# A change to a kernel

A Trainium2 kernel in Tile for eight cores. Each change is traced through the code before it is run; then its result is given, and at the end why.

## The inputs

From the reference program:

~~~python
D_MODEL = 2048
BATCH = 1
SEQ = 256
DEPTH = 2
N_META = 16
EPS = 1e-6
NEG = -1e30
ATT_BLOCK = 128
SWA_HEADS = 16
SWA_KV_HEADS = 4
SWA_HEAD_DIM = 64
SWA_WINDOW = 128
MLA_HEADS = 16
MLA_Q_RANK = 512
MLA_KV_RANK = 256
MLA_NOPE_DIM = 64
MLA_ROPE_DIM = 32
MLA_V_DIM = 64
ROPE_THETA = 10000.0
REC_EXPAND = 128
REC_HEADS = D_MODEL // REC_EXPAND
REC_VDIM = D_MODEL // REC_HEADS
REC_CHUNK = 64
D_FF = 5632
CONV_WIDTH = 3
N_ATT_LAYERS = (DEPTH + 1) // 2
N_REC_LAYERS = DEPTH // 2
SWA_Q = SWA_HEADS * SWA_HEAD_DIM
SWA_KV = SWA_KV_HEADS * SWA_HEAD_DIM
ATT_IN = SWA_Q + 2 * SWA_KV + MLA_Q_RANK + MLA_KV_RANK + MLA_ROPE_DIM
ATT_OUT = SWA_Q + MLA_HEADS * MLA_V_DIM
REC_K = REC_HEADS * REC_EXPAND
REC_V = REC_HEADS * REC_VDIM
REC_IN = 2 * REC_K + 2 * REC_V
kernel_name = 'hybrid_swa_mla_hgrn2_convffn_meta'
_drawn_inputs = setup_float32
def setup_float32(seed: int = 0) -> dict:
    key = jax.random.key(0)
    ks = jax.random.split(key, 24)
    f32 = jnp.float32
    def w(k, shape, fan_in):
        return jax.random.normal(k, shape, f32) * (fan_in ** -0.5)
    def gain(k, shape):
        return 1.0 + 0.02 * jax.random.normal(k, shape, f32)
    NA, NR = N_ATT_LAYERS, N_REC_LAYERS
    return {
        'x': jax.random.normal(ks[0], (BATCH, SEQ, D_MODEL), f32),
        'meta_tokens': jax.random.normal(ks[1], (N_META, D_MODEL), f32),
        'mix_norm': gain(ks[2], (DEPTH, D_MODEL)),
        'ffn_norm': gain(ks[3], (DEPTH, D_MODEL)),
        'final_norm': gain(ks[4], (D_MODEL,)),
        'att_w_in': w(ks[5], (NA, D_MODEL, ATT_IN), D_MODEL),
        'att_sinks': 0.5 * jax.random.normal(ks[6], (NA, SWA_HEADS), f32),
        'mla_q_norm': gain(ks[7], (NA, MLA_Q_RANK)),
        'mla_w_uq': w(ks[8], (NA, MLA_Q_RANK, MLA_HEADS * (MLA_NOPE_DIM + MLA_ROPE_DIM)), MLA_Q_RANK),
        'mla_kv_norm': gain(ks[9], (NA, MLA_KV_RANK)),
        'mla_w_ukv': w(ks[10], (NA, MLA_KV_RANK, MLA_HEADS * (MLA_NOPE_DIM + MLA_V_DIM)), MLA_KV_RANK),
        'att_w_out': w(ks[11], (NA, ATT_OUT, D_MODEL), ATT_OUT),
        'rec_w_in': w(ks[12], (NR, D_MODEL, REC_IN), D_MODEL),
        'rec_lower_bounds': jax.random.normal(ks[13], (NR, REC_K), f32),
        'rec_out_norm': gain(ks[14], (NR, REC_VDIM)),
        'rec_w_out': w(ks[15], (NR, REC_V, D_MODEL), REC_V),
        'ffn_w_up': w(ks[16], (DEPTH, D_MODEL, D_FF), D_MODEL),
        'ffn_w_gate': w(ks[17], (DEPTH, D_MODEL, D_FF), D_MODEL),
        'ffn_conv_w': w(ks[18], (DEPTH, CONV_WIDTH, D_FF), CONV_WIDTH),
        'ffn_conv_b': 0.01 * jax.random.normal(ks[19], (DEPTH, D_FF), f32),
        'ffn_w_down': w(ks[20], (DEPTH, D_FF, D_MODEL), D_FF),
    }
def setup_float32(seed=0):
    import zlib
    import numpy as np
    out = dict(_drawn_inputs(seed))
    spreads = {}
    factors = {'mix_norm': 3.524,
     'final_norm': 8.204,
     'att_sinks': 64.0,
     'mla_q_norm': 8.0,
     'mla_kv_norm': 8.0,
     'rec_out_norm': 18.172,
     'ffn_conv_b': 39.971,
     'ffn_norm': 8.0}
    for name, (base, spread) in spreads.items():
        noise = np.random.default_rng([zlib.crc32(name.encode()), seed]).standard_normal(out[name].shape)
        drawn = base * np.exp(spread * noise) if base else spread * noise
        out[name] = jnp.asarray(drawn.astype(out[name].dtype))
    for name, factor in factors.items():
        out[name] = (out[name] * factor).astype(out[name].dtype)
    return out
def setup_inputs():
    return {k: jnp.asarray(v).astype(jnp.bfloat16) for k, v in setup_float32(0).items()}
~~~

## The kernel

This version passes the check below. Parts that the changes do not touch are left out, as marked.

~~~python
import numpy as np
import ml_dtypes
import concourse.bass as bass
from concourse import mybir
A = mybir.AluOpType
F = mybir.ActivationFunctionType
X = mybir.AxisListType.X
BF, F16, F32, I32 = mybir.dt.bfloat16, mybir.dt.float16, mybir.dt.float32, mybir.dt.int32
CORES = ("core_a", "core_b", "hbm")
EPS = 1e-6
D = 2048
HALVES = ((0, 144, ((0, 72), (72, 72))), (144, 128, ((144, 128),)))
KT = ((0, 72), (72, 72), (144, 128))
YS = 16.0
AS = 64.0
WARM = 44
EBUFS = 9
# ... lines 18 to 39 left out
def _consts16():
# ... lines 41 to 52 left out
    for nm, m in (("swa", swa), ("mla", mla)):
# ... lines 54 to 60 left out
    lv = [s == t]
# ... lines 62 to 83 left out
def kernel(tc, ins, outs):
    nc = tc.nc
    V, S, P, T = nc.vector, nc.scalar, nc.gpsimd, nc.tensor
# ... lines 87 to 90 left out
    pp = persist.__enter__()
# ... lines 92 to 97 left out
    pz = tc.sbuf_pool(name="s1p", bufs=1)
    pz_ = pz
    pz = pz.__enter__()
    def mm():
        return pm.tile([128, 512], F32, name="mm", tag="mm")
    def tp(dt=F32):
        return pt.tile([128, 512 if dt == F32 else 1024], dt, name="tp", tag="tp")
    wdmas = []
# ... lines 106 to 112 stand in the diff
                mybir.DependencyInfo(mybir.DependencyClass.Sync, mybir.DependencyReason.DATA),
                reason="keep the DMA queues shallow for the exchanges",
            )
        wdmas.append(d)
        return d
    def queue_after(ins, other):
        tc.add_manual_dep(
            ins.ins, other.ins.name,
# ... lines 121 to 127 stand in the diff
    rot, selm = _consts32()
    dA, dB = nc.inline_tensor(a16, name="c16a"), nc.inline_tensor(b16, name="c16b")
    dR, dS = nc.inline_tensor(rot, name="crot"), nc.inline_tensor(selm, name="csel")
    dbf = nc.inline_tensor(np.eye(128).astype(ml_dtypes.bfloat16), name="cbf")
    xA = pz.tile([72, 2, 256], BF, name="xA")
# ... lines 133 to 140 stand in the diff
    sel = pe.tile([24, 256], F32, name="sel")
    lraw = pe.tile([128, 1], BF, name="lraw")
    sraw = pe.tile([128, 2], BF, name="sraw")
    wuq_raw = pe.tile([128, 4, 192], BF, name="wuq_raw")
    wukv = pe.tile([128, 2, 256], BF, name="wukv")
    cwraw = pe.tile([8, 704], BF, name="cwraw")
    oraw = pp.tile([128, 1], BF, name="oraw")
    la = nc.scalar.dma_start
# ... lines 149 to 173 stand in the diff
    C16 = {n: t16a[:, o:o + w] for n, (o, w) in oa.items()} | {n: t16b[:, o:o + w] for n, (o, w) in ob.items()}
    id16 = C16["ident"]
    onesb = pp.tile([128, 128], BF, name="onesb")
    warm = pz.tile([128, 128], BF, name="warm")
    P.memset(warm[:], 0.0)
    wps = mm()
    for _ in range(WARM):
# ... lines 181 to 189 left out
    eps1, epsy, clamp, eps2, lnsc = (cst[:, k:k + 1] for k in range(5))
    gains = pp.tile([128, 2, 5], F32, name="gains")
    gsc = pp.tile([128, 2, 5], F32, name="gsc")
    gps = tp(BF)
    for c in range(2):
        T.transpose(gps[:, 8 * c:8 * c + 5], graw[:, 128 * c:128 * c + 128], identb[0:5, 0:5])
        V.tensor_copy(gains[:, c, :], gps[:, 8 * c:8 * c + 5])
    V.tensor_scalar(gsc[:], gains[:], 1.0 / YS, None, A.mult)
    lgain = pe.tile([128, 1], F32, name="lgain")
    sink = pe.tile([128, 2], F32, name="sink")
# ... lines 200 to 206 stand in the diff
        V.tensor_copy(lgain[0:96, :], lraw[0:96, :])
        V.tensor_copy(sink[:], sraw[:])
        V.tensor_scalar(nsink[:], sraw[:], -1.0, None, A.mult)
    def mla_weights():
        for h in range(2):
            P.tensor_copy(wuq[:, :, h, 0:96], wuq_raw[:, :, 96 * h:96 * h + 96])
            P.tensor_copy(wuq[:, :, h, 96:112], wuq_raw[:, :, 96 * h + 80:96 * h + 96])
            P.tensor_copy(wuq[:, :, h, 112:128], wuq_raw[:, :, 96 * h + 64:96 * h + 80])
            P.tensor_copy(wukk[:, :, 64 * h:64 * h + 64], wukv[:, :, 128 * h:128 * h + 64])
    def late_consts():
        V.tensor_copy(ogain[:], oraw[:])
        ps = tp(BF)
        for j in range(6):
            m = 128 if j < 5 else 64
            T.transpose(ps[0:m, 8 * j:8 * j + 8], cwraw[:, 128 * j:128 * j + m], identb[0:8, 0:8])
        V.tensor_copy(cw[:, 0:5, :], ps[:, 0:40].rearrange("p (j r) -> p j r", j=5))
        V.tensor_copy(cw[0:64, 5, :], ps[0:64, 40:48])
    N = [h[1] for h in HALVES]
# ... lines 225 to 230 left out
    ssg = [[lssg[i][0:8, :]] + [sh(pp, [8, N[i]], F32, f"ssg{i}_{k}") for k in range(1, 5)] for i in range(2)]
    hg = [sh(pp, [128, 8, 2, N[i]], F16, f"hg{i}") for i in range(2)]
    og = [[sh(pp, [128, 8, N[i]], F16, f"og{i}_{k}") for k in range(2)] for i in range(2)]
    actg = [[sh(pp, [128, 8 if j < 5 else 4, N[i]], F16, f"act{i}_{j}") for j in range(6)] for i in range(2)]
    zd = [[sh(pe, [128, 8, N[i]], F16, f"zd{i}_{k}") for k in range(3)] for i in range(2)]
    latg = [sh(pe, [128, 6, N[i]], F16, f"latg{i}") for i in range(2)]
    hs = [pp.tile([128, 2, N[i]], F32, name=f"hs{i}") for i in range(2)]
    NSEM = 62
    with tc.collective(replica_groups=G, shared_outs=[t[:] for t in shared], sems=NSEM) as cc:
        nsem = [0]
        def send(dst, src, acq, **how):
            sem = cc.sems[nsem[0]]
            nsem[0] += 1
            inc = cc.remote_dma_broadcast_einops(dst, src, remote_sem=sem, **how)
            cc.wait_inc(sem, inc, acquire=[acq[:]])
# ... lines 246 to 248 left out
        def rows_to_rstd(i, g8, scale, eps, name, lo=0):
            n = N[i] - lo
            ps = tp()
            T.matmul(ps[:, 0:n], ones32[:], g8[:, lo:], start=True, stop=True)
            r = pp.tile([128, n], F32, name=name, tag=f"rstd{i}", bufs=2)
            rms(r[:], ps[:, 0:n], scale, eps)
            return r
# ... lines 256 to 262 left out
        def send_ss(pool, i, sq, k, lo=0):
            n = N[i] - lo
            ps = tp()
            for c in range(2):
                T.matmul(ps[0:1, 0:n], onesb[:, 0:1], sq[:, c, :], start=c == 0, stop=c == 1)
            row = pool.tile([1, n], F32, name="ssrow", tag=f"ssrow{i}", bufs=2)
            V.tensor_copy(row[:], ps[0:1, 0:n])
            send(ssg[i][k][:, lo:], row[:], ssg[i][k], repeat="R p t -> S (R p) t")
        s1st = {}
        def s1a(i):
            t0, n, tiles = HALVES[i]
            ps = tp(BF)
            pv = ps[:, 0:2 * n].rearrange("p (c t) -> p c t", c=2)
            for c in range(2):
                for k, (q0, qn) in enumerate(tiles):
                    src = xA[:, k, 128 * c:128 * c + 128] if i == 0 else xB[:, 128 * c:128 * c + 128]
# ... lines 279 to 283 left out
            sq = pz.tile([128, 2, n], BF, name=f"sq1{i}")
            S.activation(sq[:], pv, F.Square)
            s1st[i] = h1, sq
        def s1b(i):
            t0, n, tiles = HALVES[i]
            h1, sq = s1st[i]
            zq = pz.tile([128, 8, n], F16, name=f"zq{i}")
            zkv = pz.tile([128, 8, n], F16, name=f"zkv{i}")
            zl = pz.tile([128, 6, n], F16, name=f"zl{i}")
            zr = pz.tile([128, n], F16, name=f"zr{i}")
            def group(lts, evict):
                ps = mm()
                for k, lt in enumerate(lts):
                    for c in range(2):
                        T.matmul(ps[:, k * n:k * n + n], lt(c), h1[:, c, :], start=c == 0, stop=c == 1)
                evict(ps[:, 0:len(lts) * n].rearrange("p (k t) -> p k t", t=n))
            def lat(a):
                o, w = (512, 4) if a < 4 else (1024, 2)
                return lambda c: w1[c][:, o + a % 4:o + 128 * w:w]
            group([lat(a) for a in range(0, 3)], lambda p: V.tensor_copy(zl[:, 0:3, :], p))
            group([lat(a) for a in range(3, 6)], lambda p: S.copy(zl[:, 3:6, :], p))
            ps = tp()
            for c in range(2):
# ... lines 307 to 316 stand in the diff
                def ev(p, j0=j0):
                    for s2 in range(2):
                        dst = zkv[:].rearrange("p (j s) t -> p j s t", s=2)[:, j0:j0 + 2, s2, :]
                        (S.copy if s2 else V.tensor_copy)(dst, p)
                group([lambda c, j=j: wkv[c][:, 128 * j:128 * j + 128] for j in range(j0, j0 + 2)], ev)
            send(zd[i][1][:], zkv[:], zd[i][1][:], rearrange="R p S t -> S p R t")
            send(zd[i][2][96:128], zr[96:128, :], zd[i][2][96:128], repeat="R p t -> S p R t")
            yield
            for g, (a, b) in enumerate(((0, 3), (3, 6), (6, 8))):
                group([lambda c, k=k: w1q[c][:, 128 * k:128 * k + 128] for k in range(a, b)],
                      lambda p, a=a, b=b, g=g: lastev.append((S.copy if g % 2 else V.tensor_copy)(zq[:, a:b, :], p)))
            send(zd[i][0][:], zq[:], zd[i][0][:], rearrange="R p S t -> S p R t")
            yield
        def residual(i, pss, scale, gi, ssk, lo=0):
# ... lines 331 to 339 left out
            sq = pp.tile([128, 2, n], BF, name="sq", tag=f"sq{i}")
# ... lines 341 to 345 left out
        def ship(i, y, lo=0):
            send(hview(i, lo).rearrange("p r c t -> p r (c t)"), y[:].rearrange("p c t -> p (c t)"), hg[i][:],
                 repeat="R p f -> S p R f")
        def proj(i, w, srcs, gi, ssk, lo=0):
            n = N[i] - lo
            pss = [mm(), mm()]
            for z0 in (0, 8):
# ... lines 353 to 377 stand in the diff
            for j in range(5):
                for k in range(2):
                    wload(wdn[l][j][:, 4 * k:4 * k + 4, :], dv[4 * k:4 * k + 4, 128 * j:128 * j + 128, :].rearrange("r p n -> p r n"))
            dl = dv[:, 640:704, :].rearrange("r (a p) n -> a r p n", a=4)
            for a in range(4):
                ld(out=wdn[l][5][:, a, :], in_=dl[a])
        abuf = [pp.tile([128, 274], F16, name=f"abuf{j}") for j in range(6)]
        for j in range(6):
            P.memset(abuf[j][:, 0:2], 0.0)
        def ffn_up(l, i, ssk):
            lo = 14 if l == 1 and i == 0 else 0
            t0, nl = HALVES[i][0] + lo, N[i] - lo
# ... lines 390 to 399 stand in the diff
                        T.matmul(dst, wf(k), hv[:, k // 2, k % 2, la:], start=k == 0, stop=k == 15)
                if j < 5:
                    def col(s_):
                        if j < 2:
                            return lambda k: wa[l][k // 8][:, k % 8, s_, 128 * j:128 * j + 128]
                        o = 512 * s_ + 128 * (j - 2)
                        return lambda k: wb[l][k // 4][:, k % 4, o:o + 128]
                    gate, up = ps[:, 0:nl], ps[:, 256:256 + n]
                    run(gate, col(1))
                    run(up, col(0), la)
                else:
# ... lines 411 to 452 stand in the diff
        V.memset(lsel[0:64, 0:1], 1.0)
        V.memset(lsel[64:96, 1:2], 1.0)
        everything = {mybir.EngineType.PE, mybir.EngineType.Activation, mybir.EngineType.DVE, mybir.EngineType.Pool}
        order = tc.manual_schedule(engines=everything)
        order.__enter__()
# ... lines 458 to 462 left out
        km = [pe.tile([128, 272], F16, name=f"km{h}") for h in range(2)]
        def redsum(dst, src, rows, lhsT):
            for r in range(8):
# ... lines 466 to 473 stand in the diff
            lsq = pe.tile([128, n], BF, name=f"lsq{i}")
            cg = pe.tile([128, n], F16, name=f"cg{i}")
# ... lines 476 to 481 stand in the diff
            V.tensor_tensor(kvT[:, t0:t0 + n], pskv[:, 0:n], rstd[:], A.mult)
            yield
            ps = tp()
            T.matmul(ps[0:2, 0:n], lsel[0:96, :], lsq[0:96, :], start=True, stop=True)
            row = pe.tile([2, n], F32, name=f"lrow{i}")
            V.tensor_copy(row[:], ps[0:2, 0:n])
            send(lssg[i][8:24, :], row[:], lssg[i][8:24, :], repeat="R p t -> S (R p) t")
# ... lines 489 to 515 left out
        def attend(i, nm, lhs, rhs, vals, sinks, o):
            t0, n, tiles = HALVES[i]
            nk = t0 + n
            qn = tiles[0][1]
# ... lines 520 to 524 left out
            nm_ = pe.tile([128, 4], F32, name="nm" + u)
            for a in range(2):
                ps = mm()
                if i == 0:
                    pv = ps[0:72, 0:288].rearrange("p (h k) -> p h k", h=2)
                    ent = [(a, h, pv[:, h, :], C16["big"][0:72, 0:72], mask[0:72, 144 * a:144 * a + 144]) for h in range(2)]
                    red, dst = pv, nm_[0:72, 2 * a:2 * a + 2]
                else:
                    ent = [(0, a, ps[:, 0:272], C16["big"], mask)]
                    red, dst = ps[:, 0:272], nm_[:, a:a + 1]
# ... lines 535 to 545 left out
            Pt = pt_.tile([128, 2 * 2 * 144], F16, name="P" + u)
# ... lines 547 to 588 left out
        def s3_swa(i):
            yield from attend(i, "swa",
                   lambda h, q0, qn: qs[i][h][:, q0:q0 + qn],
                   lambda h, nk: kvT[0:64, 0:nk],
                   lambda h, kt, kn: vs[0:kn, kt, :], True, osb[i][0])
            send(og[i][0][:], osb[i][0][:], og[i][0][:], repeat="R p t -> S p R t")
            yield
        def s3_lat(i):
# ... lines 597 to 602 stand in the diff
            ln = pe.tile([128, 2, n], F32, name=f"ln{i}")
            S.activation(ln[:], ps[:, 0:2 * n].rearrange("p (s t) -> p s t", s=2), F.Ln, bias=eps2)
            fq = pe.tile([128, n], F32, name=f"fq{i}")
            rk = pe.tile([128, n], F32, name=f"rk{i}")
            S.activation(fq[:], ln[:, 0, :], F.Exp, scale=-0.5, bias=lnsc)
            S.activation(rk[:], ln[:, 1, :], F.Exp, scale=-0.5)
            V.tensor_tensor(fq[64:128, :], fq[64:128, :], rott[64:128, t0:t0 + n], A.mult)
            ps = tp()
            for k, (q0, _) in enumerate(tiles):
# ... lines 612 to 631 stand in the diff
                V.tensor_tensor(km[h][0:64, t0:t0 + n], pk[64 * h:64 * h + 64, 0:n], rk[64 * h:64 * h + 64, :], A.mult)
            for k in range(c):
                S.mul(vm[0:qn, 2 * i + k, :], pk[0:qn, 256 + 128 * k:384 + 128 * k], y[0:qn, k:k + 1])
            yield
        def s3_mla(i):
            yield from attend(i, "mla",
                   lambda h, q0, qn: qm[i][h][:, q0:q0 + qn],
                   lambda h, nk: km[h][:, 0:nk],
                   lambda h, kt, kn: vm[0:kn, kt, 64 * h:64 * h + 64], False, osb[i][1])
            send(og[i][1][:], osb[i][1][:], og[i][1][:], repeat="R p t -> S p R t")
            yield
        gens = {f"{nm}{i}": f(i) for nm, f in (("S", s2), ("W", s3_swa), ("L", s3_lat), ("M", s3_mla)) for i in range(2)}
        def att_proj(i):
            return proj(i, wout, [(k, og[i][k // 8][:, k % 8, :]) for k in range(16)], 2, 1)
# ... lines 646 to 691 stand in the diff
        pr = recp.__enter__()
        ffn_load_down(0)
        wri = [pr.tile([128, 16, 256], BF, name=f"wri{s_}") for s_ in range(4)]
        rw = ins["rec_w_in"][0].rearrange("(c p) (s n) -> s p c n", p=128, s=4)
# ... lines 696 to 709 stand in the diff
        k16 = [pr.tile([128, 2, N[i]], F16, name=f"k16_{i}") for i in range(2)]
        bs = [pr.tile([128, 2, N[i]], F32, name=f"bs{i}") for i in range(2)]
        iT = [pr.tile([128, 2, N[i]], F16, name=f"iT{i}") for i in range(2)]
        sgg = [pr.tile([128, 2, N[i]], F16, name=f"sgg{i}") for i in range(2)]
        am = [pr.tile([128, 2, 128], F16, name=f"am{i}") for i in range(2)]
        for i in range(2):
            P.memset(am[i][:], 0.0)
        kA = pr.tile([128, 2, 144], F16, name="kA")
        vr = pr.tile([128, 2, 3, 128], F16, name="vr")
        lev = C16["lev"].rearrange("p (l o t) -> p l o t", l=6, o=1)
        def rec_in(i, ssk):
            n = N[i]
            for s_ in (1, 0, 2, 3):
                ps = mm()
                for h in range(2):
                    for k in range(16):
                        T.matmul(ps[:, h * n:h * n + n], wri[s_][:, k, 128 * h:128 * h + 128], hg[i][:, k // 2, k % 2, :],
                                 start=k == 0, stop=k == 15)
# ... lines 728 to 757 stand in the diff
            b0 = 16 if i == 0 else 0
            b = bs[i]
            LV = (1, 2, 4, 8, 16, 32, 64)
# ... lines 761 to 764 left out
            def etile():
                return pr.tile([128, 2, n], F16, name="E", tag="E", bufs=EBUFS), pr.tile([128, 2, n], F32, name="D", tag="D", bufs=2)
# ... lines 767 to 785 left out
            lv = tp()[:, 0:384].rearrange("p (l h t) -> p l h t", l=6, h=2)
            l0 = tp()[0:16, 0:160].rearrange("p (l h t) -> p l h t", l=5, h=2) if i == 0 else None
            A_ = am[i]
# ... lines 789 to 795 left out
            diag(0, q16[i], k16[i])
            for li, hh in enumerate(LV):
                (x1, x2, _), (k1, _, _), (_, q2, _) = halves(Es[li], hh), halves(k16[i], hh), halves(q16[i], hh)
                V.tensor_tensor(x1, x1, k1, A.mult)
                V.tensor_tensor(x2, x2, q2, A.mult)
                if hh <= 16:
                    diag(li + 1, Es[li], Es[li])
# ... lines 803 to 823 stand in the diff
                for h in range(2):
                    for s0 in range(0, 128, 2 * hh):
                        T.matmul(ps[s0:s0 + hh, o + hh * h:o + hh * h + hh], Es[li][:, h, b0 + s0:b0 + s0 + hh],
                                 Es[li][:, h, b0 + s0 + hh:b0 + s0 + 2 * hh], start=True, stop=True)
                for s0 in range(0, 128, 2 * hh):
                    S.copy(A_[s0:s0 + hh, :, s0 + hh:s0 + 2 * hh], ps[s0:s0 + hh, o:o + 2 * hh].rearrange("p (h t) -> p h t", h=2))
            ps = mm()
            cm = []
            cross = [(Ec, 0, 16, 16, 0)] if i == 0 else [(kA, 0, 16, 0, 0), (kA, 16, 128, 0, 1)]
            for z, (kx, s0, sn, q0, vi) in enumerate(cross):
                for h in range(2):
                    T.matmul(ps[0:sn, 256 * z + 128 * h:256 * z + 128 * h + 128], kx[:, h, s0:s0 + sn], Ec[:, h, q0:q0 + 128], start=True, stop=True)
                a = pr.tile([128, 2, 128], F16, name="ac_", tag=f"ac_{i}{z}")
                S.copy(a[0:sn], ps[0:sn, 256 * z:256 * z + 256].rearrange("p (h t) -> p h t", h=2))
                cm.append((vi, sn, a))
            if i == 0:
                Dt = pr.tile([128, 2, n], F32, name="D", tag="D", bufs=2)
                P.tensor_tensor(Dt[:], b[:, :, 143:144].broadcast_to([128, 2, n]), b[:], A.subtract)
# ... lines 842 to 847 stand in the diff
                    T.matmul(po[:, h * n:h * n + 16], vr[0:16, h, 0, :], am0[:, h, :], start=True, stop=True)
                dst = po[:, h * n + b0:h * n + b0 + 128]
                for z, (vi, sn, a) in enumerate(cm):
                    T.matmul(dst, vr[0:sn, h, vi, :], a[0:sn, h, :], start=z == 0, stop=False)
                T.matmul(dst, vr[:, h, 2 * i + (1 if i == 0 else 0), :], A_[:, h, :], start=False, stop=True)
# ... lines 853 to 855 left out
            sq = pr.tile([128, 2, w], BF, name="osq", tag=f"osq{i}")
# ... lines 857 to 862 left out
            V.scalar_tensor_tensor(gr[:], gr[:], ogain[:], sgg[i][:, :, lo:], A.mult, A.mult)
            oo = pr.tile([128, 2, w], F16, name="oo", tag=f"oo{i}")
            for h in range(2):
                V.tensor_tensor(oo[:, h, :], pov[:, h, :], gr[:, h, :], A.mult)
                send(og[i][h][:, :, 0:w], oo[:, h, :], og[i][h][:], repeat="R p t -> S p R t")
            yield
# ... lines 869 to 895 stand in the diff
            for c in range(2):
                T.transpose(ps[:, 128 * c:128 * c + 128], y[:, c, :], id16)
            ot = pr.tile([128, 256], F16, name=f"ot{i}")
            V.tensor_copy(ot[:], ps[:, 0:256])
            gv = hg[i][:].rearrange("p r c t -> p (r c t)")[:, 0:2048].rearrange("p (r f) -> p r f", r=8)
            send(gv, ot[:], hg[i][:], repeat="R p f -> S p R f")
            yield
            ps = tp()
            T.matmul(ps[:, 0:1], ssg[i][4][:, lo:], ones32[:, 0:1], start=True, stop=True)
            rc = pr.tile([128, 1], F32, name=f"rc{i}")
            rms(rc[:], ps[:, 0:1], 1.0 / (D * YS * YS), epsy)
            ob_ = wri[1][:, 8 * i:8 * i + 8, :]
            for k in range(2):
                r_ = slice(4 * k, 4 * k + 4)
                if k:
                    S.mul(ob_[:, r_, :], gv[:, r_, :], rc[:])
                else:
                    V.tensor_scalar(ob_[:, r_, :], gv[:, r_, :], rc[:], None, A.mult)
# ... lines 914 to 928 stand in the diff
    recp.__exit__(None, None, None)
    for p in (pstp, psmm, persist):
        p.__exit__(None, None, None)
~~~

## The check

Each version is built for the chip and then run in the instruction-level simulator with its race detector on. The run must end, and the outputs must be finite and agree with the reference within bounds. A version can fail by a data race, a semaphore race, a deadlock, NaN or inf, wrong values, a read of memory that it has not written, or a refusal by the build. The simulator fills memory that was never written with NaN and refuses most reads of bytes that still belong to an earlier tile. Tile gives a tile its slot at its first write; tiles of one tag take their slots in the order in which the code first writes them, while other ready work may be reordered; a deadlock over slots is found when the kernel is built.

## Change 1, to the kernel above

~~~diff
--- before.py
+++ after.py
@@ -106,7 +106,7 @@
     ld = nc.sync.dma_start
     def wload(dst, src, depth=3, after=None):
         d = ld(out=dst, in_=src)
-        dep = after if after is not None else wdmas[-depth].ins if len(wdmas) >= depth else None
+        dep = after.ins if after is not None else wdmas[-depth].ins if len(wdmas) >= depth else None
         if dep is not None:
             tc.add_manual_dep(
                 d.ins, dep.name,
@@ -121,7 +121,6 @@
             mybir.DependencyInfo(mybir.DependencyClass.NoSync, mybir.DependencyReason.DATA),
             reason="its data comes late",
         )
-    S.preload_act_table_set("natural_log_exp_and_others")
     pk16a, pk16b = _consts16()
     a16, oa = _pack(pk16a, np.float16)
     b16, ob = _pack(pk16b, np.float16)
@@ -133,8 +132,10 @@
     xB = pz.tile([128, 256], BF, name="xB")
     identb = pp.tile([128, 128], BF, name="identb")
     graw = pz.tile([5, 256], BF, name="graw")
-    w1 = [pz.tile([128, 1312], BF, name=f"w1{c}") for c in range(2)]
-    w1q = [pz.tile([128, 1024], BF, name=f"w1q{c}") for c in range(2)]
+    w1t = [pp.tile([128, 8, 256], BF, name=f"w1t{k}", tag=f"wd{k}")[:].rearrange("p a n -> p (a n)") for k in range(4)]
+    w1 = [w1t[c][:, 0:1312] for c in range(2)]
+    w1q = [w1t[2][:, 1024 * c:1024 * c + 1024] for c in range(2)]
+    wkv = [w1t[3][:, 512 * c:512 * c + 512] for c in range(2)]
     t16a = pp.tile([128, a16.shape[1]], F16, name="t16a")
     t16b = pp.tile([128, b16.shape[1]], F16, name="t16b")
     rott = pe.tile([128, 816], F32, name="rott")
@@ -149,25 +150,34 @@
     la(out=xA[0:16, 0, :], in_=ins["meta_tokens"][:, :])
     la(out=xA[16:72, 0, :], in_=ins["x"][0, 0:56, :])
     la(out=xA[:, 1, :], in_=ins["x"][0, 56:128, :])
+    ld(out=identb[:], in_=dbf[:, :])
     for c in range(2):
-        ld(out=w1[c][:], in_=ins["att_w_in"][0, 128 * c:128 * c + 128, 1024:2336])
-    la(out=identb[:], in_=dbf[:, :])
+        ld(out=w1[c], in_=ins["att_w_in"][0, 128 * c:128 * c + 128, 1024:2336])
     la(out=graw[0:2, :], in_=ins["mix_norm"][:, :])
     la(out=xB[:], in_=ins["x"][0, 128:256, :])
     la(out=graw[2:4, :], in_=ins["ffn_norm"][:, :])
     la(out=graw[4:5, :], in_=ins["final_norm"].rearrange("(o p) -> o p", o=1))
+    S.preload_act_table_set("natural_log_exp_and_others")
     for c in range(2):
-        ld(out=w1q[c][:], in_=ins["att_w_in"][0, 128 * c:128 * c + 128, 0:1024])
+        ld(out=w1q[c], in_=ins["att_w_in"][0, 128 * c:128 * c + 128, 0:1024])
+    for o, src, w in ((0, "mla_q_norm", 4), (64, "mla_kv_norm", 2)):
+        for a in range(w):
+            ld(out=lraw[o + 16 * a:o + 16 * a + 16, :], in_=ins[src].rearrange("o (q a) -> a q o", a=w)[a])
     ld(out=t16a[:], in_=dA[:, :])
-    for a in range(6):
-        src, w = ("mla_q_norm", 4) if a < 4 else ("mla_kv_norm", 2)
-        ld(out=lraw[16 * a:16 * a + 16, :], in_=ins[src][0].rearrange("(q a) -> a q", a=w)[a % 4].rearrange("(q o) -> q o", o=1))
+    wout = [pe.tile([128, 8, 256], BF, name=f"wout{k}") for k in range(2)]
+    def wout_load(k):
+        wload(wout[k // 2][:, 4 * (k % 2):4 * (k % 2) + 4, :],
+              ins["att_w_out"][0, 512 * k:512 * k + 512, :].rearrange("(c p) n -> p c n", p=128), 9)
+    wout_load(0)
+    wout_load(1)
     ld(out=rott[64:128, :], in_=dR[:, :])
     ld(out=sel[:], in_=dS[:, :])
+    ld(out=wuq_raw[:], in_=ins["mla_w_uq"][0].rearrange("(p a) n -> p a n", a=4))
+    ld(out=wukv[:], in_=ins["mla_w_ukv"][0].rearrange("(p a) n -> p a n", a=2))
+    wout_load(2)
+    wout_load(3)
     ld(out=sraw[:], in_=ins["att_sinks"][0:1, :].broadcast_to([128, 2]))
     ld(out=t16b[:], in_=dB[:, :])
-    ld(out=wuq_raw[:], in_=ins["mla_w_uq"][0].rearrange("(p a) n -> p a n", a=4))
-    ld(out=wukv[:], in_=ins["mla_w_ukv"][0].rearrange("(p a) n -> p a n", a=2))
     ld(out=cwraw[0:6, :], in_=ins["ffn_conv_w"].rearrange("l i p -> (l i) p"))
     ld(out=cwraw[6:8, :], in_=ins["ffn_conv_b"][:, :])
     ld(out=oraw[:], in_=ins["rec_out_norm"].rearrange("a p -> p a"))
@@ -200,7 +210,6 @@
     nsink = pe.tile([128, 2], F32, name="nsink")
     ogain = pp.tile([128, 1], F32, name="ogain")
     cw = pp.tile([128, 6, 8], F32, name="cw")
-    wkv = [pz.tile([128, 512], BF, name=f"wkv{c}") for c in range(2)]
     wuq = pe.tile([128, 4, 2, 128], BF, name="wuq")
     wukk = pe.tile([128, 2, 128], BF, name="wukk")
     def small_consts():
@@ -307,10 +316,6 @@
                 T.matmul(ps[96:128, 0:n], w1[c][:, 1280:1312], h1[:, c, :], start=c == 0, stop=c == 1)
             V.tensor_copy(zr[96:128, :], ps[96:128, 0:n])
             send(zd[i][2][0:96], zl[:], zd[i][2][0:96], rearrange="R (S q) a t -> S (a q) R t", sizes={"q": 16})
-            if i == 0:
-                for c in range(2):
-                    V.tensor_copy(wkv[c][:].rearrange("p (j s d) -> p j s d", j=4, s=2),
-                                  w1[c][:, 0:512].rearrange("p (s j d) -> p j s d", s=2, j=4))
             send_ss(pz, i, sq, 0)
             yield
             for j0 in range(0, 4, 2):
@@ -353,25 +358,27 @@
                 for c in range(2):
                     for z, (k, s_) in enumerate(srcs[z0:z0 + 8], z0):
                         T.matmul(pss[c][:, 0:n], w[k // 8][:, k % 8, 128 * c:128 * c + 128], s_, start=z == 0, stop=z == 15)
+                yield
             y, sq = residual(i, pss, 1.0, gi, ssk, lo)
             ship(i, y, lo)
-            return lambda: send_ss(pp, i, sq, ssk, lo)
-        wa, wb, wdn = {}, {}, {}
-        def ffn_load_up(l, depth=3):
+            yield
+            send_ss(pp, i, sq, ssk, lo)
+            yield
+        wa, wb, wdn, ysave = {}, {}, {}, {}
+        def ffn_load_up(l, depth=3, after=None):
             wa[l] = [pp.tile([128, 8, 2, 256], BF, name=f"wa{l}{k}", tag=f"wa{k}") for k in range(2)]
             wb[l] = [pp.tile([128, 4, 960], BF, name=f"wb{l}{k}", tag=f"wb{k}") for k in range(4)]
             w = [ins[nm][l].rearrange("(c p) n -> p c n", p=128) for nm in ("ffn_w_up", "ffn_w_gate")]
             for s_ in (1, 0):
                 for k in range(4):
-                    wload(wa[l][k // 2][:, 4 * (k % 2):4 * (k % 2) + 4, s_, :], w[s_][:, 4 * k:4 * k + 4, 0:256], depth)
+                    wload(wa[l][k // 2][:, 4 * (k % 2):4 * (k % 2) + 4, s_, :], w[s_][:, 4 * k:4 * k + 4, 0:256], depth, after)
+                    after = None
             for k in range(4):
                 for s_ in (1, 0):
                     wload(wb[l][k][:, :, 512 * s_:512 * s_ + 448], w[s_][:, 4 * k:4 * k + 4, 256:704], depth)
-        def ffn_copy(l, after=None):
+        def ffn_copy(l):
             for k in range(4):
-                c = V.tensor_copy(wb[l][k][:, :, 448:512], wb[l][k][:, :, 896:960])
-                if after is not None:
-                    queue_after(c, after)
+                V.tensor_copy(wb[l][k][:, :, 448:512], wb[l][k][:, :, 896:960])
         def ffn_load_down(l):
             wdn[l] = [pp.tile([128, 8 if j < 5 else 4, 256], BF, name=f"wd{l}{j}", tag=f"wd{j}") for j in range(6)]
             dv = ins["ffn_w_down"][l].rearrange("(r i) n -> r i n", r=8)
@@ -390,10 +397,9 @@
             la = 2 if lo else 0
             n = nl - la
             hv = hview(i, lo)
+            out = None
             for j in range(6):
                 m = 128 if j < 5 else 64
-                if j == 4 and i == 0:
-                    ffn_copy(l, last_w)
                 ps = mm()
                 def run(dst, wf, la=0):
                     for k in range(16):
@@ -411,42 +417,54 @@
                     run(ps[:, 0:nl], lambda k: wb[l][k // 4][:, k % 4, 384:512])
                     gate, up = ps[64:128, 0:nl], ps[0:64, la:nl]
                 if j == 0:
+                    yield
                     r16 = rows_to_rstd(i, ssg[i][ssk], 1.0 / (D * YS * YS), epsy, f"r16_{l}{i}", lo)
                 rg = r16[0:m, :] if j < 5 else r16[64:128, :]
                 a = abuf[j]
                 tap = lambda k: cw[0:m, j, 3 * l + k:3 * l + k + 1]
                 V.tensor_tensor(a[0:m, 2 + t0:2 + t0 + nl], gate, rg, A.mult)
-                w = pp.tile([128, n], F32, name="w", tag="w", bufs=3)
-                last_w = V.scalar_tensor_tensor(w[0:m, :], up, 1.0 / AS, r16[0:m, la:], A.mult, A.mult)
                 c1 = pp.tile([128, n], F32, name="c1", tag="c1", bufs=3)
                 b0 = t0 + la
                 S.activation(c1[0:m, :], a[0:m, 2 + b0:2 + b0 + n], F.Identity, bias=cw[0:m, j, 6 + l:7 + l], scale=tap(2))
+                w = pp.tile([128, n], F32, name="w", tag="w", bufs=3)
+                V.scalar_tensor_tensor(w[0:m, :], up, 1.0 / AS, r16[0:m, la:], A.mult, A.mult)
+                if out is not None:
+                    out()
                 V.scalar_tensor_tensor(c1[0:m, :], a[0:m, 1 + b0:1 + b0 + n], tap(1), c1[0:m, :], A.mult, A.add)
                 V.scalar_tensor_tensor(c1[0:m, :], a[0:m, b0:b0 + n], tap(0), c1[0:m, :], A.mult, A.add)
                 V.tensor_tensor(w[0:m, :], w[0:m, :], c1[0:m, :], A.mult)
                 sg = pp.tile([128, n], F32, name="sg", tag="sg", bufs=3)
                 sigmoid(sg[0:m, :], c1[0:m, :], c1[0:m, :])
-                ac = pp.tile([128, n], F16, name="ac", tag="ac", bufs=6)
-                V.tensor_tensor(ac[0:m, :], w[0:m, :], sg[0:m, :], A.mult)
-                dst = actg[i][j][:, :, 0:n]
-                if j < 5:
-                    send(dst, ac[:], actg[i][j][:], repeat="R p t -> S p R t")
-                else:
-                    send(dst, ac[0:64, :], actg[i][j][:], repeat="R (a q) t -> S (R q) a t", sizes={"q": 16})
+                def out(j=j, m=m, w=w, sg=sg):
+                    ac = pp.tile([128, n], F16, name="ac", tag="ac", bufs=6)
+                    V.tensor_tensor(ac[0:m, :], w[0:m, :], sg[0:m, :], A.mult)
+                    dst = actg[i][j][:, :, 0:n]
+                    if j < 5:
+                        send(dst, ac[:], actg[i][j][:], repeat="R p t -> S p R t")
+                    else:
+                        send(dst, ac[0:64, :], actg[i][j][:], repeat="R (a q) t -> S (R q) a t", sizes={"q": 16})
                 yield
+            out()
+            yield
         def ffn_down(l, i, gi, ssk):
             lo = 16 if l == 1 and i == 0 else 0
             n = N[i] - lo
             pss = [mm(), mm()]
-            for c, j in (*((c, j) for j in range(4) for c in range(2)), (0, 4), (0, 5), (1, 4), (1, 5)):
+            for js in (((c, j) for j in range(2) for c in range(2)),
+                       (*((c, j) for j in (2, 3) for c in range(2)), (0, 4), (0, 5), (1, 4), (1, 5))):
+                for c, j in js:
                     nr = 8 if j < 5 else 4
                     for r in range(nr):
                         T.matmul(pss[c][:, 0:n], wdn[l][j][:, r, 128 * c:128 * c + 128], actg[i][j][:, r, 0:n],
                                  start=j == 0 and r == 0, stop=j == 5 and r == nr - 1)
+                yield
             y, sq = residual(i, pss, AS, gi, ssk, lo)
             if l == 0:
                 ship(i, y)
-            return y, lambda: send_ss(pp, i, sq, ssk, lo)
+            ysave[l, i] = y
+            yield
+            send_ss(pp, i, sq, ssk, lo)
+            yield
         lastev = []
         lsel = pe.tile([128, 2], BF, name="lsel")
         V.memset(lsel[0:96, :], 0.0)
@@ -466,8 +484,6 @@
                 T.matmul(dst, lhsT, src[rows, r, :], start=r == 0, stop=r == 7)
         def s2(i):
             t0, n, tiles = HALVES[i]
-            rstd = rows_to_rstd(i, ssg[i][0], 1.0 / D, eps1, f"r1_{i}")
-            yield
             full = slice(0, 128)
             psl = mm()
             redsum(psl[0:96, 0:n], zd[i][2], slice(0, 96), id16[0:96, 0:96])
@@ -476,6 +492,8 @@
             S.mul(cg[0:96, :], psl[0:96, 0:n], lgain[0:96, :])
             send(latg[i][:], cg[0:96, :], latg[i][:], repeat="R (a q) t -> S (R q) a t", sizes={"q": 16})
             S.activation(lsq[0:96, :], psl[0:96, 0:n], F.Square)
+            yield
+            rstd = rows_to_rstd(i, ssg[i][0], 1.0 / D, eps1, f"r1_{i}")
             yield
             pskv = mm()
             redsum(pskv[:, 0:n], zd[i][1], full, id16)
@@ -597,6 +615,20 @@
             t0, n, tiles = HALVES[i]
             qn = tiles[0][1]
             c = len(tiles)
+            pqs = []
+            for h in range(2):
+                pq = mm()
+                for a in range(4):
+                    T.matmul(pq[:, 0:n], wuq[:, a, h, :], latg[i][:, a, :], start=a == 0, stop=a == 3)
+                pqs.append(pq)
+            pk = mm()
+            for a in range(2):
+                T.matmul(pk[:, 0:n], wukk[:, a, :], latg[i][:, 4 + a, :], start=a == 0, stop=a == 1)
+            wk = wukv[:].rearrange("p a (h s d) -> p a s h d", h=2, s=2)
+            for k, (q0, _) in enumerate(tiles):
+                for a in range(2):
+                    T.matmul(pk[0:qn, 256 + 128 * k:384 + 128 * k], latg[i][:, 4 + a, q0 - t0:q0 - t0 + qn], wk[:, a, 1],
+                             start=a == 0, stop=a == 1)
             ps = tp()
             for s_ in range(2):
                 T.matmul(ps[:, s_ * n:s_ * n + n], sel[:, 128 * s_:128 * s_ + 128], lssg[i][:], start=True, stop=True)
@@ -612,20 +644,6 @@
                 T.matmul(ps[0:qn, k:k + 1], lssg[i][:, q0 - t0:q0 - t0 + qn], sel[:, 128:129], start=True, stop=True)
             y = pe.tile([128, 2], F32, name=f"rkc{i}")
             rms(y[0:qn, 0:c], ps[0:qn, 0:c], 1.0, eps2[0:qn, :])
-            pqs = []
-            for h in range(2):
-                pq = mm()
-                for a in range(4):
-                    T.matmul(pq[:, 0:n], wuq[:, a, h, :], latg[i][:, a, :], start=a == 0, stop=a == 3)
-                pqs.append(pq)
-            pk = mm()
-            for a in range(2):
-                T.matmul(pk[:, 0:n], wukk[:, a, :], latg[i][:, 4 + a, :], start=a == 0, stop=a == 1)
-            wk = wukv[:].rearrange("p a (h s d) -> p a s h d", h=2, s=2)
-            for k, (q0, _) in enumerate(tiles):
-                for a in range(2):
-                    T.matmul(pk[0:qn, 256 + 128 * k:384 + 128 * k], latg[i][:, 4 + a, q0 - t0:q0 - t0 + qn], wk[:, a, 1],
-                             start=a == 0, stop=a == 1)
             yield
             for h, pq in enumerate(pqs):
                 V.tensor_tensor(qm[i][h][:], pq[:, 0:n], fq[:], A.mult)
@@ -646,46 +664,30 @@
         def go(steps):
             for g in steps.split():
                 next(gens[g])
+        U = {(l, i): ffn_up(l, i, 1 if l == 0 else 3) for l in range(2) for i in range(2)}
+        Dn = {(l, i): ffn_down(l, i, 1 if l == 0 else 4, 2 if l == 0 else 4) for l in range(2) for i in range(2)}
+        for c in range(2):
+            V.tensor_copy(wkv[c].rearrange("p (j s d) -> p j s d", j=4, s=2),
+                          w1[c][:, 0:512].rearrange("p (s j d) -> p j s d", s=2, j=4))
         s1a(0)
         s1a(1)
-        z0, z1 = s1b(0), s1b(1)
+        gens["Z0"], gens["Z1"] = s1b(0), s1b(1)
+        go("Z0 Z0 Z0 Z1")
         small_consts()
-        for _ in range(3):
-            next(z0)
-        next(z1)
-        go("S0 S0")
-        next(z1)
+        go("S0 S0 Z1")
         mla_weights()
-        next(z1)
-        late_consts()
+        go("Z1")
         pz_.__exit__(None, None, None)
         attp = tc.sbuf_pool(name="attp", bufs=1)
         pt_ = attp.__enter__()
-        def split_load(pool, nm, src, depth=3):
-            w = [pool.tile([128, 8, 256], BF, name=f"{nm}{k}") for k in range(2)]
-            for k in range(4):
-                wload(w[k // 2][:, 4 * (k % 2):4 * (k % 2) + 4, :], src[512 * k:512 * k + 512, :].rearrange("(c p) n -> p c n", p=128), depth)
-            return w
-        wout = split_load(pt_, "wout", ins["att_w_out"][0], 2)
-        tc.add_manual_dep(
-            wdmas[0].ins, lastev[-1].ins.name,
-            mybir.DependencyInfo(mybir.DependencyClass.Sync, mybir.DependencyReason.DATA), reason="the first exchange goes ahead",
-        )
-        ffn_load_up(0, 2)
+        ffn_load_up(0, 3, lastev[-1])
         osb = [[pt_.tile([128, N[i]], F16, name=f"o{i}{k}") for k in range(2)] for i in range(2)]
-        go("S0 S0 S1 S1 S0 S0 S0 W0 S1 S1 L0 L0 W0 M0 S1 S1 S1 W0 M0 W1 W0 M0 L1 M0 L1 W1 M1 W1 M1 W1")
-        p0 = att_proj(0)
-        go("M1")
-        p0()
-        go("M1")
-        order.__exit__(None, None, None)
-        order = tc.manual_schedule(engines={mybir.EngineType.PE, mybir.EngineType.Pool})
-        order.__enter__()
-        U = {(l, i): ffn_up(l, i, 1 if l == 0 else 3) for l in range(2) for i in range(2)}
-        next(U[0, 0])
-        p1 = att_proj(1)
-        next(U[0, 0])
-        p1()
+        gens |= {"P0": att_proj(0), "P1": att_proj(1), "U0": U[0, 0], "U1": U[0, 1], "D0": Dn[0, 0], "D1": Dn[0, 1]}
+        go("S1 S1 S0 S0 S0 S0 S0 L0 L0 W0 S1 S1 M0 W0 S1 S1 M0 W0 S1 M0 W0")
+        late_consts()
+        go("M0 L1 L1 P0 W1 P0 P0 M1 W1 M1 U0 P0 U0 W1 W1 U0 M1 M1 U0 P1 P1 P1")
+        ffn_copy(0)
+        go("U0 P1 U0 U0 U0")
         attp.__exit__(None, None, None)
         early.__exit__(None, None, None)
         recp = tc.sbuf_pool(name="recp", bufs=1)
@@ -696,14 +698,13 @@
         for s_ in (1, 0, 2, 3):
             for k in range(4):
                 wload(wri[s_][:, 4 * k:4 * k + 4, :], rw[s_][:, 4 * k:4 * k + 4, bass.ds(pid * 256, 256)])
-        for g in (U[0, 0], U[0, 1]):
-            for _ in g:
-                pass
-        wro = split_load(pr, "wro", ins["rec_w_out"][0])
+        go("U1 U1 U1 U1 U1 U1 U1 U1")
+        wro = [pr.tile([128, 8, 256], BF, name=f"wro{k}") for k in range(2)]
+        for k in range(4):
+            wload(wro[k // 2][:, 4 * (k % 2):4 * (k % 2) + 4, :],
+                  ins["rec_w_out"][0, 512 * k:512 * k + 512, :].rearrange("(c p) n -> p c n", p=128))
         ffn_load_up(1)
-        _, p0 = ffn_down(0, 0, 1, 2)
-        _, p1 = ffn_down(0, 1, 1, 2)
-        p0()
+        go("D0 D0 D0 D1 D0 D1 D1")
         ffn_load_down(1)
         RT = (((0, 16), (16, 128)), ((0, 128),))
         q16 = [pr.tile([128, 2, N[i]], F16, name=f"q16_{i}") for i in range(2)]
@@ -728,30 +729,38 @@
                 if s_ == 1:
                     r16 = rows_to_rstd(i, ssg[i][ssk], 1.0 / (D * YS * YS), epsy, f"rr_{i}")
                     rb = r16[:].rearrange("p (o t) -> p o t", o=1).broadcast_to([128, 2, n])
+                yield
                 pv = ps[:, 0:2 * n].rearrange("p (h t) -> p h t", h=2)
                 if s_ == 2:
                     V.tensor_tensor(iT[i][:], pv, rb, A.mult)
                     yield
+                    V.tensor_tensor(q16[i][:], zq_[:], sq_[:], A.mult)
+                    yield
+                    continue
+                if s_ == 3:
                     for h in range(2):
                         pz = tp(F16)
                         for k, (q0, qn) in enumerate(RT[i]):
                             T.transpose(pz[0:qn, 128 * k:128 * k + 128], iT[i][:, h, q0:q0 + qn], id16)
                             S.copy(vr[0:qn, h, 2 * i + k, :], pz[0:qn, 128 * k:128 * k + 128])
                     yield
-                    continue
                 z = pr.tile([128, 2, n], F32, name="z", tag=f"z{i}", bufs=2)
-                zt = pr.tile([128, 2, n], F32, name="zt", tag="zt")
                 V.tensor_tensor(z[:], pv, rb, A.mult)
                 if s_ == 1:
                     softplus_neg(z[:], z[:])
                     for h in range(2):
                         V.tensor_tensor_scan(bs[i][:, h, :], onesb[:, 0:1].broadcast_to([128, n]), z[:, h, :], 0.0, A.mult, A.add)
-                    S.activation(zt[:], z[:], F.Exp, scale=-1.0)
-                    S.activation(k16[i][:], zt[:], F.Identity, bias=1.0, scale=-1.0)
+                    yield
+                    S.activation(z[:], z[:], F.Exp, scale=-1.0)
+                    S.activation(k16[i][:], z[:], F.Identity, bias=1.0, scale=-1.0)
                 else:
+                    zt = pr.tile([128, 2, n], F32, name="zt", tag="zt")
                     softplus_neg(zt[:], z[:])
                     S.activation(zt[:], zt[:], F.Exp, scale=-1.0)
-                    (V if s_ == 0 else P).tensor_tensor((q16 if s_ == 0 else sgg)[i][:], z[:], zt[:], A.mult)
+                    if s_ == 0:
+                        zq_, sq_ = z, zt
+                    else:
+                        P.tensor_tensor(sgg[i][:], z[:], zt[:], A.mult)
                 yield
         def rec_core(i):
             n = N[i]
@@ -803,21 +812,8 @@
             if i == 0:
                 V.tensor_tensor(Ec[:, :, 16:144], q16[0][:, :, 16:144], Ec[:, :, 16:144], A.mult)
                 V.tensor_tensor(Ec[:, :, 0:16], k16[0][:, :, 0:16], Ec[:, :, 0:16], A.mult)
-                t0_ = pr.tile([16, 5, 2, 16], F16, name="t0_")
-                V.tensor_tensor(t0_[:], l0, lev[0:16, 0:5, :, 0:16].broadcast_to([16, 5, 2, 16]), A.mult)
-                a0 = pr.tile([16, 2, 16], F32, name="a0")
-                V.tensor_reduce(a0[:], t0_[:].rearrange("p l h t -> p h t l"), X, A.add)
-                am0 = pr.tile([16, 2, 16], F16, name="headatt")
-                V.tensor_copy(am0[:], a0[:])
             else:
                 V.tensor_tensor(Ec[:], q16[1][:], Ec[:], A.mult)
-            tl = pr.tile([128, 6, 2, 32], F16, name="tl", tag="tl")
-            V.tensor_tensor(tl[:], lv, lev.broadcast_to([128, 6, 2, 32]), A.mult)
-            al = pr.tile([128, 2, 32], F32, name="al", tag=f"al{i}")
-            V.tensor_reduce(al[:], tl[:].rearrange("p l h t -> p h t l"), X, A.add)
-            for z in range(4):
-                c = slice(32 * z, 32 * z + 32)
-                (S.copy if z % 2 else V.tensor_copy)(A_[c, :, c], al[c, :, :])
             yield
             ps = mm()
             for li, hh, o in ((5, 32, 0), (6, 64, 64)):
@@ -842,6 +838,21 @@
                 S.activation(kA[:], Dt[:], F.Exp, scale=-1.0)
                 P.tensor_tensor(kA[:], kA[:], k16[0][:], A.mult)
             yield
+            if i == 0:
+                t0_ = pr.tile([16, 5, 2, 16], F16, name="t0_")
+                V.tensor_tensor(t0_[:], l0, lev[0:16, 0:5, :, 0:16].broadcast_to([16, 5, 2, 16]), A.mult)
+                a0 = pr.tile([16, 2, 16], F32, name="a0")
+                V.tensor_reduce(a0[:], t0_[:].rearrange("p l h t -> p h t l"), X, A.add)
+                am0 = pr.tile([16, 2, 16], F16, name="headatt")
+                V.tensor_copy(am0[:], a0[:])
+            tl = pr.tile([128, 6, 2, 32], F16, name="tl", tag="tl")
+            V.tensor_tensor(tl[:], lv, lev.broadcast_to([128, 6, 2, 32]), A.mult)
+            al = pr.tile([128, 2, 32], F32, name="al", tag=f"al{i}")
+            V.tensor_reduce(al[:], tl[:].rearrange("p l h t -> p h t l"), X, A.add)
+            for z in range(4):
+                c = slice(32 * z, 32 * z + 32)
+                (S.copy if z % 2 else V.tensor_copy)(A_[c, :, c], al[c, :, :])
+            yield
             po = mm()
             for h in range(2):
                 if i == 0:
@@ -869,27 +880,11 @@
         def rec_proj(i):
             lo = 14 if i == 0 else 0
             return proj(i, wro, [(k, og[i][k % 2][:, k // 2, 0:N[i] - lo]) for k in (*range(0, 16, 2), *range(1, 16, 2))], 3, 3, lo)
-        R = [rec_in(i, 2) for i in range(2)]
-        C = [rec_core(i) for i in range(2)]
-        def go(steps):
-            for g in steps.split():
-                next({"R": R, "C": C}[g[0]][int(g[1])])
-        go("R0")
-        p1()
-        go("C0 R0 R0 R0 R0 C0 C0 R1 C1 C0 R1 C0 R1 R1 R1 C1 C1")
-        p0 = rec_proj(0)
-        go("C1")
-        p0()
-        next(U[1, 0])
-        go("C1")
-        for _ in range(3):
-            next(U[1, 0])
-        p1 = rec_proj(1)
-        next(U[1, 0])
-        p1()
-        for g in (U[1, 0], U[1, 1]):
-            for _ in g:
-                pass
+        gens |= {f"R{i}": rec_in(i, 2) for i in range(2)} | {f"C{i}": rec_core(i) for i in range(2)}
+        gens |= {"P0": rec_proj(0), "P1": rec_proj(1), "U0": U[1, 0], "U1": U[1, 1], "D0": Dn[1, 0]}
+        go("R0 D1 R0 R0 R0 R0 C0 R0 R0 R0 R0 R0 R1 C0 C0 C0 R0 R1 R1 R1 C0 R1 C1 R1 C0 R1 R1 R1 R1 C1 C1 C1 R1 P0 P0 P0 C1 U0 P0 U0 C1 U0 U0")
+        ffn_copy(1)
+        go("P1 P1 P1 U0 P1 U0 U0 U0 U1 U1 U1 U1 U1 U1 U1 U1")
         def final(i, y):
             lo = N[i] - 128
             ps = tp(F16)
@@ -914,15 +909,16 @@
                 nc.sync.dma_start(out=out[0, 128 * i:128 * i + 128, 1024 * k:1024 * k + 1024].rearrange("t (r f) -> t r f", r=4),
                                   in_=ob_[:, r_, :])
             yield
-        y0, p0 = ffn_down(1, 0, 4, 4)
-        y1, p1 = ffn_down(1, 1, 4, 4)
-        p0()
-        f0 = final(0, y0)
+        gens["D1"] = Dn[1, 1]
+        go("D0 D0 D0 D1 D0")
+        f0 = final(0, ysave[1, 0])
         next(f0)
+        go("D1")
         next(f0)
-        p1()
-        f1 = final(1, y1)
+        go("D1")
+        f1 = final(1, ysave[1, 1])
         next(f1)
+        go("D1")
         next(f1)
         order.__exit__(None, None, None)
         assert nsem[0] <= NSEM, nsem[0]
~~~

### Trace

1. The hunks in diff order.
 - `wload`: `after` becomes an instruction wrapper and is read as `after.ins`.
 - The ACT table preload moves below the scalar-queue loads.
 - `w1`, `w1q` and `wkv` become views of four `pp` tiles under tags `wd0`..`wd3`. `wout` moves from `attp` to `pe`. The `lraw` loads are re-expressed.
 - The `wkv` copy moves ahead of `s1a`.
 - `proj`, `ffn_up`, `ffn_down` and `rec_in` get more yields. The `ac` product and its send are deferred one trip. `ffn_copy` is called from outside.
 - `s2` computes `rstd` after the latents. `s3_lat` puts the `pq`/`pk` matmuls first.
 - `rec_in` defers the `q16` product and the transposes. `rec_core` moves the `tl`/`al` work later.
 - The step strings are rewritten, and one manual schedule over four engines covers everything.

2. Do the new views fit, and who else owns those bytes? `w1t` is `[128, 8, 256]` BF, or 2048 columns. `w1` takes 1312, `w1q` 1024*2 = 2048 and `wkv` 512*2 = 1024. The first three tiles are first written by DMA, the fourth by `V.tensor_copy(wkv[c]...`. The next tiles of these tags are `wdn[0][j]`, of the same shape, written by `ffn_load_down(0)`, which the code reaches after all `Z1` steps. Their DMAs wait for the release of `w1t`, and `s1b` was its last reader.

3. Is `wkv` read before it is written? The copy now stands before `s1a(0)`. It reads `w1[c][:, 0:512]`, loaded by `ld(out=w1[c], ...)`. Its first reader is the second step of `Z0`. The tracked dependency orders load, copy and matmul.

4. `lraw`: the old index `a % 4` for a = 4, 5 gave kv rows at partitions 64 and 80. The new pair (o=64, a=0,1) gives the same, and `"o (q a) -> a q o"` indexed by `a` is `[16, 1]`. Same contents.

5. Space: `wout` is 2*4096 = 8192 B per partition, added to `pe` and removed from `attp`. `pz` loses 2*2624 + 2*2048 + 2*1024 = 11392 B. Neither `pe+pz` nor `pe+attp` grows.

6. `wload` chain: the four `wout` loads use depth 9 with at most 3 earlier entries, so they carry no dependency. `ffn_load_up(0, 3, lastev[-1])` runs after `Z1` has run three times, so `lastev` is filled. After the first load `after = None`, and `wdmas[-3]` exists because four `wout` entries precede.

7. Step counts, since an excess `next` would raise and a missing one would drop a send.
 - `s1b` has 3: Z0 3, Z1 1+1+1.
 - `S` kept its number: old 2+5 and 2+2+3; new S0 2+5, S1 2+2+2+1.
 - W0, M0, W1 and M1 run 4 each, as before; L runs 2 each.
 - `proj` has 4: P0 1+2+1, P1 3+1, in both phases.
 - `ffn_up` has 2+5+1 = 8: U0 4+4, U1 8, in both layers.
 - `ffn_down` has 4: layer 0 D0 4, D1 3+1; layer 1 D0 4, D1 1+1+1+1.
 - `rec_in` has 3+2+3+3 = 11: R0 1+4+5+1, R1 1+3+1+1+4+1.
 - `rec_core` was driven 5 times and gained one yield: C0 1+3+1+1, C1 1+3+1+1.

8. Does any consumer run before its producer? `U0` step 1 reads `hg[0]`, shipped by the third P0. Step 2 reads `ssg[0][1]`, sent by the fourth, and the string has `U0 P0 U0`. The first R1 follows `D1`'s fourth step. `ffn_copy(0)` follows four U0 steps, while j=5 is multiplied in step 7. `late_consts` precedes U0, so `cw` is written. `final(0, ...)` starts after the third D0, which sets `ysave[1, 0]`, and its second `next` comes after the fourth D0.

9. `q16` is now written in the eighth R step. C0 steps 2 to 4 come after ten R0 steps, and C1 steps 2 to 4 after ten R1 steps. Could C step 1 read `q16`? The old string ran C0 once after a single R0, when only `bs` and `k16` existed, so step 1 cannot need it. `sgg` (step 11) precedes C step 5, and `vr` (step 10) precedes `po`.

10. Tag `zt`: R0's s=0 tile is read last in R0 step 8; the next is written in R0 step 11, and R1's in R1 steps 5 and 11. R1 step 5 comes after R0 step 11 in the string. No tile of one buffer is requested before its predecessor's last read is in program order. Tag `z{i}` has two buffers: s=3 needs the s=1 slot, freed by the `k16` activation.

11. Deferred `out`: at trip j, `w` and `sg` of j-1 are alive with `w`, `c1` of j, two at most of three buffers. The closure binds j, m, w and sg by default arguments, and the last `out()` runs after the loop. All six `actg` sends remain.

12. `rec_core`: `lv` and `l0` (two tp banks for i=0) now live until C0 step 4. Between comes C0 step 3, which prints no `tp`; R1's `rows_to_rstd` sits in step 1. For i=1, only `lv` is held across C1 step 3. The off-diagonal copies into `A_` now precede the diagonal ones; their blocks are disjoint, and the reader is `po` after both.

13. PSUM slots of `mm`: P0 holds two banks while W1 step 1 takes two. L holds three, as before. R0's s=3 bank and R1's s=1 bank coexist with the two banks of C0 step 3. The `bufs` of `pm` and the body of `attend` are left out, so this cannot be counted out. Four slots would cover the printed holds; whether more are alive in `attend` is not printed.

14. Accumulation: the `pss` groups now span a yield. Each `pss[c]` is its own bank, and two live tiles never share one. The Trainium skill's PSUM page says a `first_mm` clears bits only in its own bank, so W1's matmuls between P0's halves leave the partial sums intact.

15. Remote overwrites: P0 of the recurrence ships into `hg[0]`. A peer may do so only after every core's `og` arrived; each `og` depends on `po`, issued on TensorE after R0's last `hg` matmul. The Trainium skill's TensorE page says MATMULs start and complete in program order, so those reads are finished. `og`, `actg` and the final `hg` send follow the same chain through a full exchange.

16. All engines now run in code order, with each send ahead of its wait at the same program point on every core. Progress by program order holds unless a slot count fails (step 13). The number of sends is unchanged against `NSEM = 62`.

17. Forecast: no printed line gives a fault. The riskiest new access is the load of `wdn[0]` over the `w1t` bytes, closed by the shared tag `wd{k}`. The remaining doubt is the unprinted PSUM slot count, which would show as a deadlock at build.

Verdict before the run: it passes the check (chance of passing: 80 in 100).

### Result

The version passed the check.

## Why change 1 passed

A near version read memory that it had not written, or went out of bounds:

~~~text
concourse.bass_interp.WorkerFailure: Worker process crashed during simulation: 1 (exit code 1), 2 (exit code 1), 3 (exit code 1), 4 (exit code 1), 5 (exit code 1), 8 (exit code 1)
Worker 1 raised RuntimeError: Attempt to read data for sbuf tensor ssg0_1_240 (id: 42) accessed memory that's uninitialized
(The other workers' errors are in this exception's `raised`, and on stderr.)
~~~

From that version to this one:

~~~diff
--- before.py
+++ after.py
@@ -418,4 +418,5 @@
                     gate, up = ps[64:128, 0:nl], ps[0:64, la:nl]
                 if j == 0:
+                    yield
                     r16 = rows_to_rstd(i, ssg[i][ssk], 1.0 / (D * YS * YS), epsy, f"r16_{l}{i}", lo)
                 rg = r16[0:m, :] if j < 5 else r16[64:128, :]
@@ -665,5 +666,5 @@
                 next(gens[g])
         U = {(l, i): ffn_up(l, i, 1 if l == 0 else 3) for l in range(2) for i in range(2)}
-        Dn = {(l, i): ffn_down(l, i, 2 if l == 0 else 4, 2 if l == 0 else 4) for l in range(2) for i in range(2)}
+        Dn = {(l, i): ffn_down(l, i, 1 if l == 0 else 4, 2 if l == 0 else 4) for l in range(2) for i in range(2)}
         for c in range(2):
             V.tensor_copy(wkv[c].rearrange("p (j s d) -> p j s d", j=4, s=2),
@@ -685,5 +686,5 @@
         go("S1 S1 S0 S0 S0 S0 S0 L0 L0 W0 S1 S1 M0 W0 S1 S1 M0 W0 S1 M0 W0")
         late_consts()
-        go("M0 L1 L1 P0 W1 P0 P0 M1 W1 M1 U0 P0 W1 W1 U0 M1 M1 U0 P1 P1 P1")
+        go("M0 L1 L1 P0 W1 P0 P0 M1 W1 M1 U0 P0 U0 W1 W1 U0 M1 M1 U0 P1 P1 P1")
         ffn_copy(0)
         go("U0 P1 U0 U0 U0")
@@ -698,5 +699,5 @@
             for k in range(4):
                 wload(wri[s_][:, 4 * k:4 * k + 4, :], rw[s_][:, 4 * k:4 * k + 4, bass.ds(pid * 256, 256)])
-        go("U1 U1 U1 U1 U1 U1 U1")
+        go("U1 U1 U1 U1 U1 U1 U1 U1")
         wro = [pr.tile([128, 8, 256], BF, name=f"wro{k}") for k in range(2)]
         for k in range(4):
@@ -882,7 +883,7 @@
         gens |= {f"R{i}": rec_in(i, 2) for i in range(2)} | {f"C{i}": rec_core(i) for i in range(2)}
         gens |= {"P0": rec_proj(0), "P1": rec_proj(1), "U0": U[1, 0], "U1": U[1, 1], "D0": Dn[1, 0]}
-        go("R0 D1 R0 R0 R0 R0 C0 R0 R0 R0 R0 R0 R1 C0 C0 C0 R0 R1 R1 R1 C0 R1 C1 R1 C0 R1 R1 R1 R1 C1 C1 C1 R1 P0 P0 P0 C1 P0 U0 C1 U0 U0")
+        go("R0 D1 R0 R0 R0 R0 C0 R0 R0 R0 R0 R0 R1 C0 C0 C0 R0 R1 R1 R1 C0 R1 C1 R1 C0 R1 R1 R1 R1 C1 C1 C1 R1 P0 P0 P0 C1 U0 P0 U0 C1 U0 U0")
         ffn_copy(1)
-        go("P1 P1 P1 U0 P1 U0 U0 U0 U1 U1 U1 U1 U1 U1 U1")
+        go("P1 P1 P1 U0 P1 U0 U0 U0 U1 U1 U1 U1 U1 U1 U1 U1")
         def final(i, y):
             lo = N[i] - 128
~~~

The easiest break is the first trip of `ffn_up(0, 0)`. It needs `hg[0]`, shipped in the third step of `P0`, and `ssg[0][1]`, sent by `send_ss` in the fourth. The string runs three `P0` steps, then `U0 P0 U0`. The new `yield` under `if j == 0:` ends the first `U0` step after the gate and up matmuls. `rows_to_rstd(i, ssg[i][ssk], ...)` therefore runs in the second `U0` step, after `P0` has made its send.

The rule lies in `cc.wait_inc`: by default it holds no engine, and this core's later reads and writes of the buffers in `acquire=` wait for the count. A read that the code issues before the send does not wait for that count.

The near version lacked that `yield` and ran `U0 P0 W1 W1 U0`. Its first `U0` step read `ssg[0][1]` one step before the send. The message names exactly that buffer, `ssg0_1_240`, as uninitialized.

The extra step also makes `ffn_up` eight steps long, and the strings supply eight. The near version's `Dn` passed gain index 2 in layer 0, where the kernel before the change passed 1. Wrong values from that are likely, but not run, since the read failed first. The passing version passes 1.

On a chip. No chip run of this version is shown, and a pass in the simulator leaves that open.

The trace in hindsight. The forecast was right. Step 8 decided it: it places the read of `ssg[0][1]` in the second `U0` step, after the fourth `P0`, which is the order that the near version broke.

Step 7 is false in "P0 1+2+1, P1 3+1, in both phases": in the recurrence phase `P0` runs 3+1, still four steps. Step 16 is false in "All engines now run in code order": the schedule set lists PE, Activation, DVE and Pool, and loads on `nc.sync` are outside it.

Step 13 rested on left-out lines (the body of `attend` and the slot count of `pm`). The pass settles that doubt for the build, as no deadlock over slots was found.

To carry over. When generator steps are interleaved anew, check for each received buffer that the step that reads it is run after the step that makes the send and declares its wait, because a read issued earlier does not wait for that send's arrival.
